# A change to a kernel

A Trainium2 kernel in raw Bass. Each change is traced through the code before it is run; then its result is given, and at the end why.

## The inputs

From the reference program:

~~~python
D_MODEL = 1024
BATCH = 1
SEQ = 2048
DEPTH = 2
CHUNK = 64
HEAD_DIM = 64
RMS_EPS = 1e-6
ATTN_SCALE = HEAD_DIM ** -0.5
A_HEADS = 4
A_V_DIM = 2 * HEAD_DIM
A_QK = A_HEADS * 2 * HEAD_DIM
A_WIDTH = A_HEADS * A_V_DIM
A_Q_BLOCK = 128
B_HEADS = 8
B_KV_HEADS = 2
B_GROUP = B_HEADS // B_KV_HEADS
B_WIDTH = B_HEADS * HEAD_DIM
B_KV = B_KV_HEADS * HEAD_DIM
WINDOW = 128
WINDOW_CHUNKS = WINDOW // CHUNK
T5_BUCKETS = 32
T5_MAX_DIST = 128
C_HEADS = 16
C_WIDTH = C_HEADS * HEAD_DIM
C_LEFT_CHUNKS = 8
C_BAND = (C_LEFT_CHUNKS + 1) * CHUNK
C_REL_CLIP = 128
EVEN_SIZES = (A_QK, A_QK, A_WIDTH, A_WIDTH, B_WIDTH, B_KV, B_KV, B_WIDTH)
EVEN_IN = 2 * A_QK + 2 * A_WIDTH + 2 * B_WIDTH + 2 * B_KV
EVEN_OUT = A_WIDTH + B_WIDTH
ODD_IN = 4 * C_WIDTH
N_EVEN = (DEPTH + 1) // 2
N_ODD = DEPTH // 2
kernel_name = 'chunk_causal_hybrid_diffattn_swa_chunkattn'
_drawn_inputs = setup_inputs
def setup_inputs(seed: int = 0) -> dict:
    key = jax.random.key(seed)
    ks = jax.random.split(key, 12)
    def nrm(k, shape, scale):
        return jax.random.normal(k, shape, jnp.float32) * scale
    return {
        'x': nrm(ks[0], (BATCH, SEQ, D_MODEL), 1.0),
        'norm_g': 1.0 + nrm(ks[1], (DEPTH, D_MODEL), 0.02),
        'final_g': 1.0 + nrm(ks[2], (D_MODEL,), 0.02),
        't5_table': nrm(ks[3], (T5_BUCKETS, A_HEADS + B_HEADS), 0.2),
        'w_in_even': nrm(ks[4], (N_EVEN, D_MODEL, EVEN_IN), D_MODEL ** -0.5),
        'w_out_even': nrm(ks[5], (N_EVEN, EVEN_OUT, D_MODEL), EVEN_OUT ** -0.5),
        'lam_params': nrm(ks[6], (N_EVEN, 4, HEAD_DIM), 0.1),
        'subln_g': 1.0 + nrm(ks[7], (N_EVEN, A_V_DIM), 0.02),
        'sinks': nrm(ks[8], (N_EVEN, B_HEADS), 0.5),
        'w_in_odd': nrm(ks[9], (N_ODD, D_MODEL, ODD_IN), D_MODEL ** -0.5),
        'w_out_odd': nrm(ks[10], (N_ODD, C_WIDTH, D_MODEL), C_WIDTH ** -0.5),
        'c_rel_bias': nrm(ks[11], (N_ODD, C_HEADS, 2 * C_REL_CLIP + 1), 0.2),
    }
def setup_inputs(seed=0):
    import zlib
    import numpy as np
    out = dict(_drawn_inputs(seed))
    spreads = {}
    factors = {'norm_g': 4.019, 'final_g': 7.758, 'subln_g': 8.0, 'sinks': 64.0, 'c_rel_bias': 7.612}
    for name, (base, spread) in spreads.items():
        noise = np.random.default_rng([zlib.crc32(name.encode()), seed]).standard_normal(out[name].shape)
        drawn = base * np.exp(spread * noise) if base else spread * noise
        out[name] = jnp.asarray(drawn.astype(out[name].dtype))
    for name, factor in factors.items():
        out[name] = (out[name] * factor).astype(out[name].dtype)
    return out
~~~

## The kernel

This version passes the check below. Parts that the changes do not touch are left out, as marked.

~~~python
from contextlib import ExitStack
import concourse.bass as bass
from concourse import mybir
F32 = mybir.dt.float32
F32R = mybir.dt.float32r
ALU = mybir.AluOpType
ACT = mybir.ActivationFunctionType
AX = mybir.AxisListType
P = 128
SEQ, D = 2048, 1024
KC = D // P
TILES = SEQ // P
BLK = 512
NBLK = SEQ // BLK
TPB = BLK // P
HD = 64
EPS = 1e-6
SCALE = HD ** -0.5
A_HEADS, B_HEADS, B_GROUP, C_HEADS = 4, 8, 4, 16
# ... lines 20 to 24 left out
NEAR = 2 * P
REL = 383
SLAB = 256
WMAX = 320
# ... lines 29 to 51 left out
class Stage:
    def __init__(self, nc, ctx, name, before=None):
        self.nc, self.ctx, self.name, self.before = nc, ctx, name, before
        self.semaphores = []
    def clear_before(self, eng):
        for sem in self.before.semaphores if self.before else []:
            eng.sem_clear(sem)
    def sb(self, name, shape, dt=F32):
        return self.ctx.enter_context(self.nc.sbuf_tensor(f"{self.name}_{name}", shape, dt))
    def ps(self, name, shape):
        return self.ctx.enter_context(self.nc.psum_tensor(f"{self.name}_{name}", shape, F32))
    def sem(self, name):
        self.semaphores.append(self.ctx.enter_context(self.nc.semaphore(f"{self.name}_{name}")))
        return self.semaphores[-1]
    def sems(self, name, n):
        return [self.sem(f"{name}{i}") for i in range(n)]
def prepare(nc, before, keep, src, scr):
    with ExitStack() as ctx:
        st = Stage(nc, ctx, "prep", before)
# ... lines 71 to 77 left out
        row_a = st.sb("row_a", [A_HEADS, REL])
# ... lines 79 to 81 left out
        loaded, stored = st.sem("loaded"), st.sem("stored")
# ... lines 83 to 85 left out
        def _(sp):
# ... lines 87 to 91 left out
            sp.dma_start(lam_sb[:, :, :], src["lam_params"].partition_broadcast(P)[:, 0]).then_inc(loaded, 16)
            sp.dma_start(keep["sink"][:, :], src["sinks"].partition_broadcast(P)[:, 0]).then_inc(loaded, 16)
            sp.wait_ge(rows_set, 3)
            sp.dma_start(scr["row_a"], row_a[:, :]).then_inc(stored, 16)
            sp.dma_start(scr["row_b"], row_b[:, :]).then_inc(stored, 16)
            sp.dma_start(scr["row_c"], row_c[:, :]).then_inc(stored, 16)
            sp.wait_ge(stored, 48)
        @block.gpsimd
        def _(pool):
            st.clear_before(pool)
            nc.gpsimd.memset(keep["ident"][:, :], 0.0).then_inc(ident_set, 1)
# ... lines 103 to 105 left out
            nc.gpsimd.memset(keep["flip"][:, :], 0.0).then_inc(ident_set, 1)
# ... lines 107 to 114 left out
        def _(dve):
# ... lines 116 to 120 left out
            dve.wait_ge(loaded, 96)
# ... lines 122 to 130 left out
            nc.vector.tensor_scalar(row_a[:, :], row_a[:, :], tab_a[:, far:far + 1], -1.0, ALU.subtract, ALU.mult).then_inc(rows_set, 1)
            nc.vector.tensor_scalar(row_b[:, :], row_b[:, :], -1.0, None, ALU.mult).then_inc(rows_set, 1)
            nc.vector.tensor_scalar(row_c[:, :], row_c[:, :], tab_c[:, 0:1], -1.0, ALU.subtract, ALU.mult).then_inc(rows_set, 1)
            link(nc.vector.tensor_scalar(keep["sink"][:, :], keep["sink"][:, :], -1.0, None, ALU.mult))
            nc.vector.tensor_scalar(keep["sub_g"][:, :], sub_g[:, :], 1.0 - LAM_INIT, None, ALU.mult)
            dve.wait_ge(exps_set, 1)
# ... lines 137 to 143 stand in the diff
        h_lo = st.sb("h_lo", [P, KC, SEQ], F32R)
        w_raw = st.sb("w_raw", [P, KC * WMAX])
        w_hi = st.sb("w_hi", [P, 2, KC * WMAX], F32R)
        w_lo = st.sb("w_lo", [P, 2, KC * WMAX], F32R)
        hi_out = st.sb("hi_out", [P, 2, BLK], F32R)
        lo_out = st.sb("lo_out", [P, 2, BLK], F32R)
# ... lines 150 to 152 left out
        g_sb = st.sb("g", [P, D])
        ssq, mean, root, inv = (st.sb(x, [P, TILES]) for x in ("ssq", "mean", "root", "inv"))
        turned = [st.ps(f"turned{i}", [P, KC, P]) for i in range(2)]
        acc = [st.ps(f"acc{i}", [P, BLK]) for i in range(4)]
        g_loaded = st.sem("g_loaded")
        x_buf = [x_sb[:, 0, :], x_sb[:, 1, :], f_out[:, :, :].rearrange("p a b -> p (a b)")]
        x_loaded = st.sems("x_loaded", 3)
# ... lines 160 to 166 stand in the diff
        w_v = w_dram.rearrange("(c p) n -> p c n", p=P)
        x_v = x_dram.rearrange("(t p) d -> t p d", p=P)
        groups = []
        for factor, turns, col, col_step, row, row_step, n in qk:
            groups.append((turns, [(("qk", factor), [(col + j * SLAB, col_step, min(SLAB, n * P - j * SLAB))],
# ... lines 172 to 202 left out
        def act_unit(act, slab, v, du_, k, turn):
            kind, parts, _ = slab
            buf = v % 2
            act.wait_ge(mm_done, v + 1 + du_ * turn)
            if v >= 2:
                act.wait_ge(dve_done, v - 1 + du_ * turn)
                act.wait_ge(stored_a[buf], 16 * (v // 2) + 8 * du_ * turn)
            ps = acc[v % 4]
            if kind[0] == "qk":
                nc.scalar.activation(hi_out[:, buf, :], ps[:, :], ACT.Copy, scale=kind[1]).then_inc(act_done, 1)
            elif kind == "gate":
                nc.scalar.activation(sig[:, buf, :], ps[:, :], ACT.Sigmoid).then_inc(act_done, 1)
            else:
                n = sum(p[2] for p in parts) // 2
                nc.scalar.activation(f_out[:, buf, 0:n], ps[:, 0:n], ACT.Copy).then_inc(act_done, 1)
        def dve_unit(dve, slab, v, du_, k, turn):
            kind, parts, _ = slab
            buf = v % 2
            dve.wait_ge(act_done, v + 1 + du_ * turn)
            if v >= 2:
                dve.wait_ge(stored_a[buf], 16 * (v // 2) + 8 * du_ * turn)
                dve.wait_ge(stored_b[buf], 16 * (v // 2) + 8 * du_ * turn)
            ps = acc[v % 4]
            if kind[0] == "qk":
                nc.vector.scalar_tensor_tensor(out=lo_out[:, buf, :], in0=ps[:, :], scalar=kind[1], in1=hi_out[:, buf, :].bitcast(F32),
                                               op0=ALU.mult, op1=ALU.subtract).then_inc(dve_done, 1)
            elif kind == "gate":
                nc.vector.tensor_tensor(f_out[:, buf, :], ps[:, :], sig[:, buf, :], ALU.mult).then_inc(dve_done, 1)
            else:
                n = sum(p[2] for p in parts) // 2
                nc.vector.tensor_copy(f_out[:, buf, n:2 * n], ps[:, n:2 * n]).then_inc(dve_done, 1)
        @block.gpsimd
        def _(pool):
            st.clear_before(pool)
            def body(slab, s, ds_, u, du_, turn, before):
# ... lines 238 to 240 left out
                at = 0
                for first, step, width in slab[1]:
                    pool.dma_start(w_raw[:, 0:KC * n].rearrange("p (c n) -> p c n", c=KC)[:, :, at:at + width],
                                   w_v[:, :, bass.ds(first + step * turn, width)]).then_inc(w_loaded, 16 * (2 // len(slab[1])))
# ... lines 245 to 247 left out
                if s >= 2:
                    pool.wait_ge(mm_done, u - before + du_ * turn)
                pool.wait_ge(w_loaded, 32 * (s + 1) + 32 * ds_ * turn)
                stand(pool, held_pool)
                nc.gpsimd.tensor_copy(w_hi[:, s % 2, 0:KC * n], w_raw[:, 0:KC * n]).then_inc(w_hi_done, 1)
                pool.wait_ge(w_hi_done, s + 1 + ds_ * turn)
                nc.gpsimd.tensor_tensor(w_lo[:, s % 2, 0:KC * n], w_raw[:, 0:KC * n], w_hi[:, s % 2, 0:KC * n].bitcast(F32),
                                        ALU.subtract).then_inc(w_lo_done, 1)
            each_slab(pool, body)
        @block.sync
        def _(sp):
            if norm:
                sp.dma_start(g_sb[:, :], g_dram.partition_broadcast(P)).then_inc(g_loaded, 16)
            def store(slab, v, du_, k, turn):
                kind, parts, (row, row_step) = slab
                buf = v % 2
                if kind[0] == "qk":
                    chunks = parts[0][2] // P
                    b, c = divmod(k, chunks)
                    rows = bass.ds(row + c * P + row_step * turn, P)
                    sp.wait_ge(act_done, v + 1 + du_ * turn)
                    sp.dma_start(qh[rows, b * BLK:(b + 1) * BLK], hi_out[:, buf, :].bitcast(F32)).then_inc(stored_a[buf], 16)
                    sp.wait_ge(dve_done, v + 1 + du_ * turn)
                    sp.dma_start(ql[rows, b * BLK:(b + 1) * BLK], lo_out[:, buf, :].bitcast(F32)).then_inc(stored_b[buf], 16)
                elif kind == "gate":
                    b, c = divmod(k, 2)
                    rows = bass.ds(row + c * P + row_step * turn, P)
                    sp.wait_ge(dve_done, v + 1 + du_ * turn)
                    for part, sem in enumerate((stored_a[buf], stored_b[buf])):
                        at = part * BLK // 2
                        sp.dma_start(gt[rows, b * BLK + at:b * BLK + at + BLK // 2], f_out[:, buf, at:at + BLK // 2]).then_inc(sem, 16)
                else:
                    n = sum(p[2] for p in parts) // 2
                    sp.wait_ge(dve_done, v + 1 + du_ * turn)
                    for part, sem in enumerate((stored_a[buf], stored_b[buf])):
                        sp.dma_start(v_dram[k * P:(k + 1) * P, bass.ds(row + part * n + row_step * turn, n)],
                                     f_out[:, buf, part * n:(part + 1) * n]).then_inc(sem, 16)
            for t in range(TILES):
# ... lines 286 to 295 stand in the diff
                    for k in range(units_of(slab)):
                        store(slab, u + k, du_, k, turn)
            each_slab(sp, body)
            for sem in stored_a + stored_b:
                sp.wait_ge(sem, 16 * (total_units // 2))
        @block.scalar
        def _(act):
            first = groups[0][1][0]
# ... lines 304 to 310 left out
            act.wait_ge(w_loaded, 32)
            nc.scalar.activation(w_hi[:, 0, 0:n], w_raw[:, 0:n], ACT.Copy).then_inc(w_hi_done, 1)
            for t in range(TILES + 1):
                if norm and t < TILES:
                    act.wait_ge(mean_done, t + 1)
                    nc.scalar.activation(root[:, t:t + 1], mean[:, t:t + 1], ACT.Sqrt).then_inc(root_done, 1)
                    if t + 1 < TILES:
                        square(t + 1)
# ... lines 319 to 327 stand in the diff
                        act_unit(act, slab, u + k, du_, k, turn)
            each_slab(act, body)
        @block.vector
        def _(dve):
            first = groups[0][1][0]
# ... lines 333 to 344 left out
            for t in range(TILES + 1):
                if norm and t < TILES:
# ... lines 347 to 349 left out
                    nc.vector.scalar_tensor_tensor(out=x_buf[t % 3], in0=x_buf[t % 3], scalar=inv[:, t:t + 1],
                                                   in1=g_sb[:, :], op0=ALU.mult, op1=ALU.mult).then_inc(xn_done, 1)
                    if t + 1 < TILES:
                        mean_square(t + 1)
                if t == 0:
                    dve.wait_ge(w_hi_done, 1)
                    nc.vector.tensor_tensor(w_lo[:, 0, 0:n], w_raw[:, 0:n], w_hi[:, 0, 0:n].bitcast(F32), ALU.subtract).then_inc(w_lo_done, 1)
                if t >= 1:
# ... lines 358 to 366 stand in the diff
                        dve_unit(dve, slab, u + k, du_, k, turn)
            each_slab(dve, body)
        @block.tensor
        def _(pe):
            def transposes(t):
                if norm:
                    pe.wait_ge(xn_done, t + 1)
                else:
                    pe.wait_ge(x_loaded[t % 3], 16 * (t // 3 + 1))
                if t >= 2:
                    pe.wait_ge(h_lo_done, t - 1)
                for c in range(KC):
                    last = nc.tensor.transpose(turned[t % 2][:, c, :], x_buf[t % 3][:, c * P:(c + 1) * P], keep["ident"][:, :])
                last.then_inc(turned_done, 1)
            def body(slab, s, ds_, u, du_, turn, before):
                kind, parts, _ = slab
                n = sum(p[2] for p in parts)
# ... lines 384 to 392 stand in the diff
                    if v >= 4:
# ... lines 394 to 399 stand in the diff
                            if kind == "v":
                                last = nc.tensor.matmul(acc[v % 4][:, 0:n], ht[:, c, k * P:(k + 1) * P], wt[:, half, c * n:(c + 1) * n], **flags)
                            else:
                                b, cc = divmod(k, n // P)
                                last = nc.tensor.matmul(acc[v % 4][:, :], wt[:, half, c * n + cc * P:c * n + (cc + 1) * P],
                                                        ht[:, c, b * BLK:(b + 1) * BLK], **flags)
# ... lines 406 to 414 stand in the diff
        k_sb = [[st.sb(f"k{b}{m}", [P, SEQ], F32R) for m in range(2)] for b in range(2)]
        q_sb = [[[st.sb(f"q{b}{m}{s}", [P, SEQ], F32R) for s in range(2)] for m in range(2)] for b in range(2)]
        v_sb = st.sb("v", [P, 2, TILES, P])
        bias = st.sb("bias", [P, A_HEADS, BLK])
        prob = [[st.sb(f"prob{b}{m}", [P, SEQ]) for m in range(2)] for b in range(2)]
        prob_t = st.sb("prob_t", [P, 2, SEQ])
        bias_raw = prob[1][1][:, 0:A_HEADS * NEAR].rearrange("p (h j) -> p h j", h=A_HEADS)
# ... lines 422 to 434 left out
        head_loaded = [st.sems(f"head_loaded{b}_", NBLK) for b in range(2)]
        bias_loaded, flipped, bias_made, mask_set, chain = (st.sem(x) for x in ("bias_loaded", "flipped", "bias_made", "mask_set", "chain"))
        qk_done, max_done, exp_done, diff_done, turned_done, prob_t_done, pv_done, out_done, sq_done = (
            st.sem(x) for x in ("qk_done", "max_done", "exp_done", "diff_done", "turned_done", "prob_t_done", "pv_done", "out_done", "sq_done"))
        mean_done, root_done, norm_done, norm_turned, norm_out, stored = (
            st.sem(x) for x in ("mean_done", "root_done", "norm_done", "norm_turned", "norm_out", "stored"))
# ... lines 441 to 443 left out
        part = 0
        for g, (h, i) in enumerate(steps):
            for m in range(2):
# ... lines 447 to 449 left out
                for end in cuts:
                    parts[g, m].append((part, at, end - at))
                    at = end
                    part += 1
        turns = {}
        group = 0
        for g, (h, i) in enumerate(steps):
            turns[g] = []
            for at in range(0, i + 1, TPB):
                turns[g].append((group, at, min(TPB, i + 1 - at)))
                group += 1
        G = len(steps)
# ... lines 462 to 469 stand in the diff
                    sp.wait_ge(pv_done, TILES * (h - 1))
                for n in range(NBLK):
                    cols = slice(n * BLK, (n + 1) * BLK)
                    loaded = head_loaded[b][n]
                    for m in range(2):
                        q_at = (2 * h + m) * HD
                        k_at = A_W + q_at
                        for part_, at, other in ((scr["qh"], 0, HD), (scr["ql"], HD, 0)):
                            sp.dma_start(k_sb[b][m][at:at + HD, cols].bitcast(F32), part_[k_at:k_at + HD, cols]).then_inc(loaded, 16)
                            sp.dma_start(q_sb[b][m][0][at:at + HD, cols].bitcast(F32), part_[q_at:q_at + HD, cols]).then_inc(loaded, 16)
                            sp.dma_start(q_sb[b][m][1][other:other + HD, cols].bitcast(F32), part_[q_at:q_at + HD, cols]).then_inc(loaded, 16)
                    sp.dma_start(v_sb[:, b, n * TPB:(n + 1) * TPB, :],
                                 scr["v0"][cols, h * P:(h + 1) * P].rearrange("(t p) c -> p t c", p=P)).then_inc(loaded, 16)
            for h in range(A_HEADS):
                sp.wait_ge(norm_out, NBLK * (h + 1))
                sp.dma_start(scr["ot"][h * P:(h + 1) * P, :], prob[h // 2][h % 2][:, :]).then_inc(stored, 16)
            sp.wait_ge(stored, 16 * A_HEADS)
        @block.gpsimd
        def _(pool):
            st.clear_before(pool)
            nc.gpsimd.memset(bias[:, :, 0:BLK - NEAR], 0.0).then_inc(mask_set, 1)
            pool.wait_ge(mask_set, 1)
            pool.wait_ge(bias_made, A_HEADS // 2)
            nc.gpsimd.memset(bias[0:HD, :, BLK - HD:BLK], MASKED).then_inc(mask_set, 1)
        @block.tensor
        def _(pe):
            def qk(g, m, k):
# ... lines 497 to 499 left out
                if m == 0 and k == 0 and i % TPB == 0:
                    pe.wait_ge(head_loaded[h % 2][i // TPB], 16 * LOADS * (h // 2 + 1))
                n, at, tiles = parts[g, m][k]
# ... lines 503 to 509 left out
            def transposes(g, k):
                if k >= len(turns[g]):
                    return
                n, at, tiles = turns[g][k]
                pe.wait_ge(diff_done, n + 1)
                if n >= 2:
                    pe.wait_ge(prob_t_done, n - 1)
                for t in range(tiles):
                    last = nc.tensor.transpose(turned[n % 2][:, t * P:(t + 1) * P], prob[g % 2][0][:, (at + t) * P:(at + t + 1) * P], keep["ident"][:, :])
                last.then_inc(turned_done, 1)
            def pv(g, k):
# ... lines 521 to 523 left out
                n, at, tiles = turns[g][k]
                pe.wait_ge(prob_t_done, n + 1)
                if k == 0 and g >= 1:
                    pe.wait_ge(out_done, g)
                for t in range(at, at + tiles):
# ... lines 529 to 535 stand in the diff
            for g in range(G + 2):
                for k in range(NBLK if g < G else 0):
                    qk(g, 0, k)
                for k in range(NBLK if g >= 2 else 0):
# ... lines 540 to 544 left out
            for n in range(A_HEADS * NBLK):
                pe.wait_ge(norm_done, TPB * (n + 1))
# ... lines 547 to 552 left out
        def _(dve):
# ... lines 554 to 558 left out
            def maxima(g, m):
# ... lines 560 to 572 left out
                n, at, tiles = parts[g, m][-1]
# ... lines 574 to 577 left out
            def difference(g):
# ... lines 579 to 585 left out
                for n, at, tiles in turns[g]:
                    cols = slice(at * P, (at + tiles) * P)
# ... lines 588 to 613 left out
        def _(act):
# ... lines 615 to 625 left out
            def leave(g):
                if g >= 2:
                    act.wait_ge(pv_done, g - 1)
                for n, at, tiles in turns[g]:
                    act.wait_ge(turned_done, n + 1)
                    nc.scalar.activation(prob_t[:, g % 2, at * P:(at + tiles) * P], turned[n % 2][:, 0:tiles * P], ACT.Copy).then_inc(prob_t_done, 1)
# ... lines 632 to 646 left out
            nc.scalar.activation(root[:, :], mean[:, :], ACT.Sqrt).then_inc(root_done, 1)
            for n in range(A_HEADS * NBLK):
                h, b = divmod(n, NBLK)
                act.wait_ge(norm_turned, n + 1)
# ... lines 651 to 657 stand in the diff
        q_sb = [[st.sb(f"q{b}{s}", [P, SEQ], F32R) for s in range(2)] for b in range(2)]
        v_sb = st.sb("v", [P, 2, TILES, HD])
        WIDE = (back + 1) * P
        SPARE = 1 if sinks else 0
        bias_all = st.sb("bias_all", [P, heads, NEAR + SPARE])
        bias_raw = st.sb("bias_raw", [P, heads, NEAR])
# ... lines 664 to 673 left out
        HALVES = 2
        HALF = SEQ // HALVES
        head_loaded = [st.sems(f"head_loaded{b}_", HALVES) for b in range(2)]
        bias_loaded, flipped, bias_made, bias_masked, bias_set, chain = (
            st.sem(x) for x in ("bias_loaded", "flipped", "bias_made", "bias_masked", "bias_set", "chain"))
        qk_done, max_done, exp_done, zero_set, scaled, turned_done, prob_t_done, pv_done, o_done = (
            st.sem(x) for x in ("qk_done", "max_done", "exp_done", "zero_set", "scaled", "turned_done", "prob_t_done", "pv_done", "o_done"))
        stored = st.sems("stored", 2)
# ... lines 682 to 688 stand in the diff
        MASKS = 4 if sinks else 3
        PERIOD = 2 * TILES
        G = heads * TILES
        BLOCKS = PERIOD // TPB
# ... lines 693 to 699 left out
                step(G + k, 0)
        def width(k):
            return min(k % TILES, back) + 1
# ... lines 703 to 710 stand in the diff
                cols_v = bass.ds(h // group * HD + 2 * HD * turn, HD)
# ... lines 712 to 723 stand in the diff
                    n = h * NBLK + b
                    sp.wait_ge(o_done, n + 1 + BLOCKS * turn)
                    sp.dma_start(scr["ot"][rows, b * BLK:(b + 1) * BLK], o_out[:, n % 2, :]).then_inc(stored[n % 2], 16)
# ... lines 727 to 740 left out
            for b in range(2):
                sp.wait_ge(stored[b], 16 * heads * NBLK // 2)
        @block.gpsimd
        def _(pool):
# ... lines 745 to 753 left out
            pool.wait_ge(bias_made, heads // 2)
# ... lines 755 to 760 left out
            def pick(h, turn):
                if h >= 2 or not isinstance(turn, int):
                    pool.wait_ge(max_done, TILES * (h - 1) + PERIOD * turn)
                stand(pool, held_pool)
                nc.gpsimd.tensor_copy(bias[:, h % 2, WIDE - NEAR:WIDE + SPARE], bias_all[:, bass.ds(h + 2 * turn, 1), :]).then_inc(bias_set, 1)
            def weights(turn):
                cols = bass.ds(turn * W_PART, W_PART)
# ... lines 768 to 782 left out
            pool.wait_ge(w_lo_done, heads // 2)
        @block.tensor
        def _(pe):
            def step(k, turn):
                first = isinstance(turn, int)
                base = PERIOD * turn
                if k < G:
                    b, i, w = k // TILES % 2, k % TILES, width(k)
                    if i * P % HALF == 0:
                        pe.wait_ge(head_loaded[b][i * P // HALF], 16 * LOADS * (1 + turn))
                    if k >= 2 or not first:
                        pe.wait_ge(max_done if sinks else exp_done, k - 1 + base)
# ... lines 795 to 812 left out
                if k >= LAG_V or not first:
# ... lines 814 to 816 left out
                    if j % TPB == 0 and (n >= 2 or not first):
                        pe.wait_ge(o_done, n - 1 + BLOCKS * turn)
                    w = width(j)
                    for t in range(w):
                        tile = j % TILES - w + 1 + t
# ... lines 822 to 828 stand in the diff
                bank = turned[:, n % 2 * BLK:(n % 2 + 1) * BLK]
                nc.tensor.matmul(bank, keep["flip"][:, :], bias_raw[:, 2 * n:2 * n + 2, :], start=True, stop=True).then_inc(flipped, 1)
            pe.wait_ge(bias_made, heads // 2)
            if sinks:
# ... lines 833 to 835 left out
        def _(dve):
            for n in range(heads // 2):
                dve.wait_ge(flipped, n + 1)
                bank = turned[:, n % 2 * BLK:(n % 2 + 1) * BLK]
                nc.vector.tensor_copy(bias_all[:, 2 * n:2 * n + 2, 0:NEAR], bank.rearrange("p (h j) -> p h j", h=2)).then_inc(bias_made, 1)
# ... lines 841 to 846 left out
            def step(k, turn):
                first = isinstance(turn, int)
                base = PERIOD * turn
                def link(ins):
                    count["n"] += 1
                    ins.then_inc(chain, 1)
                    dve.wait_ge(chain, count["n"] + LINKS * (turn - 1 if not first else 0))
                if k < G:
                    b, i, w, j = k // TILES % 2, k % TILES, width(k), k % 4
                    s_ps = logits[k % 2]
                    if i == 0:
                        dve.wait_ge(bias_set, k // TILES + 1 + 2 * turn)
# ... lines 859 to 884 left out
        def _(act):
            def step(k, turn):
                first = isinstance(turn, int)
# ... lines 888 to 914 left out
def output(nc, before, name, keep, scr, x_dram, w_hi, w_lo, y_dram, norm_dram, gain_dram):
    with ExitStack() as ctx:
        st = Stage(nc, ctx, name, before)
        o_sb = st.sb("o", [P, 2, KC, BLK])
        g_sb = st.sb("g", [P, 2, KC, BLK])
# ... lines 920 to 924 left out
        gain = st.sb("gain", [P, D])
        ssq, mean, root, inv = (st.sb(x, [P, TILES]) for x in ("ssq", "mean", "root", "inv"))
        acc = [st.ps(f"acc{i}", [P, BLK]) for i in range(4)]
# ... lines 928 to 933 stand in the diff
        gt = scr["gt"].rearrange("(c p) t -> p c t", p=P)
        x_v, y_v, n_v = (None if d is None else d.rearrange("(t p) d -> t p d", p=P) for d in (x_dram, y_dram, norm_dram))
        block = ctx.enter_context(nc.Block())
        @block.gpsimd
        def _(pool):
            st.clear_before(pool)
        @block.sync
        def _(sp):
            def load_block(b):
# ... lines 943 to 950 stand in the diff
                sp.dma_start(x_sb[:, t % 2, :], x_v[t]).then_inc(x_loaded[t % 2], 16)
            load_block(0)
            load_x(0)
# ... lines 954 to 966 left out
            for s in n_stored + (y_stored if y_v is not None else []):
                sp.wait_ge(s, 16 * TILES // 2)
        @block.scalar
        def _(act):
            def hi(t):
# ... lines 972 to 975 left out
                nc.scalar.activation(m_hi[:, t % 2, :, :], o_sb[:, t // TPB % 2, :, tokens], ACT.Copy).then_inc(hi_done, 1)
# ... lines 977 to 987 left out
        def _(dve):
            links = [0]
            def link(ins):
                links[0] += 1
# ... lines 992 to 1000 stand in the diff
                dve.wait_ge(hi_done, t + 1)
                nc.vector.tensor_tensor(m_lo[:, t % 2, :, :], m, m_hi[:, t % 2, :, :].bitcast(F32), ALU.subtract).then_inc(lo_done, 1)
            split(0)
            dve.wait_ge(gain_loaded, 16)
            for t in range(TILES):
# ... lines 1006 to 1012 left out
                for half in range(2):
                    u = 2 * t + half
                    dve.wait_ge(mm_done, u + 1)
                    cols = slice(half * BLK, (half + 1) * BLK)
                    nc.vector.tensor_tensor(y_sb[:, t % 2, cols], acc[u % 4][:, :], x_sb[:, t % 2, cols], ALU.add).then_inc(y_done, 1)
# ... lines 1018 to 1040 left out
A_W = A_HEADS * 2 * HD
# ... lines 1042 to 1046 left out
def trunk(nc, src, out):
    scr = {name: nc.dram_tensor(f"scr_{name}", shape, dt, kind="Internal").ap() for name, shape, dt in (
        ("qh", (2 * C_W, SEQ), F32), ("ql", (2 * C_W, SEQ), F32), ("gt", (D, SEQ), F32), ("ot", (D, SEQ), F32),
        ("v0", (SEQ, A_W + B_KV), F32), ("v1", (SEQ, C_W), F32), ("x1", (SEQ, D), F32), ("xn", (SEQ, D), F32),
        ("row_a", (A_HEADS, REL), F32), ("row_b", (B_HEADS, REL), F32), ("row_c", (C_HEADS, REL), F32))}
# ... lines 1052 to 1062 stand in the diff
                        v_cols=[(1, [([(2 * A_W, 0, WMAX)], (0, 0)),
                                     ([(2 * A_W + WMAX, 0, A_W - WMAX), (BV_COL, 0, B_KV)], (WMAX, 0))])],
                        qh=scr["qh"], ql=scr["ql"], gt=scr["gt"], v_dram=scr["v0"])
        stage = diff_attn(nc, stage, keep, scr)
# ... lines 1067 to 1075 stand in the diff
                        qh=scr["qh"], ql=scr["ql"], gt=scr["gt"], v_dram=scr["v1"])
# ... lines 1077 to 1083 stand in the diff
def kernel(**inputs):
    import numpy as np
    import concourse.bacc as bacc
    from concourse.bass_utils import run_bass_kernel_spmd
    nc = bacc.Bacc("TRN2", target_bir_lowering=False, num_devices=1)
    arrays = {f"in_{name}": np.ascontiguousarray(inputs[name]) for name in NAMES}
    src = {name: nc.dram_tensor(f"in_{name}", arrays[f"in_{name}"].shape, F32, kind="ExternalInput").ap() for name in NAMES}
# ... lines 1091 to 1094 left out
~~~

## The check

Each version is built for the chip and then run in the instruction-level simulator with its race detector on. The run must end, and the outputs must be finite and agree with the reference within bounds. A version can fail by a data race, a semaphore race, a deadlock, NaN or inf, wrong values, a read of memory that it has not written, or a refusal by the build. The simulator fills memory that was never written with NaN and refuses most reads of bytes that still belong to an earlier tile. The race detector takes semaphore waits and drains, with what follows from them, as order. Queue order serves between TensorE's matmuls and transposes, except in the row-tile case below; on another engine it does not order a compute instruction's write after an earlier compute instruction's read, whatever the distance. It also counts as data races, when nothing orders them, two engines on one PSUM bank and 32-partition quadrant, reads included; two matmuls from different row tiles of one tiling mode into one bank and quadrant; and two Pool instructions in which different Q7 cores both read or both write the same 16 partitions, the cores being counted from each operand's start partition. A wait on an engine's compute instruction covers its earlier compute instructions. Most reads of SBUF or PSUM bytes last written under another tensor's name are refused, padding included.

## Change 1, to the kernel above

~~~diff
--- before.py
+++ after.py
@@ -137,7 +137,7 @@
             link(nc.vector.tensor_tensor(keep["nlam"][:, :], edots[:, 1:2], edots[:, 0:1], ALU.subtract))
             link(nc.vector.tensor_scalar(keep["nlam"][:, :], keep["nlam"][:, :], -LAM_INIT, None, ALU.add))
         return st
-def project(nc, before, name, keep, x_dram, g_dram, w_dram, qk, gates, v_cols, qh, ql, gt, v_dram):
+def project(nc, before, name, keep, x_dram, g_dram, w_dram, w_loaded, qk, gates, v_cols, qh, ql, gt, v_dram):
     with ExitStack() as ctx:
         st = Stage(nc, ctx, name, before)
         h_hi = st.sb("h_hi", [P, KC, SEQ], F32R)
@@ -160,7 +160,7 @@
         norm = g_dram is not None
         sq_done, mean_done, root_done, inv_done, xn_done, turned_done, h_hi_done, h_lo_done = (
             st.sem(x) for x in ("sq_done", "mean_done", "root_done", "inv_done", "xn_done", "turned_done", "h_hi_done", "h_lo_done"))
-        w_loaded, w_hi_done, w_lo_done = (st.sem(x) for x in ("w_loaded", "w_hi_done", "w_lo_done"))
+        w_hi_done, w_lo_done = (st.sem(x) for x in ("w_hi_done", "w_lo_done"))
         mm_done, act_done, dve_done = (st.sem(x) for x in ("mm_done", "act_done", "dve_done"))
         stored_a, stored_b = st.sems("stored_a", 2), st.sems("stored_b", 2)
         held_pool = st.sem("held_pool")
@@ -286,10 +286,9 @@
                 if t >= 3:
                     sp.wait_ge(turned_done, t - 2)
                 sp.dma_start(x_buf[t % 3], x_v[t]).then_inc(x_loaded[t % 3], 16)
-                if t >= TPB and t % TPB == 2:
-                    for k in range(t // TPB * 2 - 2, t // TPB * 2):
-                        store(groups[0][1][0], k, 0, k, 0)
-            for k in range(2 * NBLK - 2, 2 * NBLK):
+                if t >= 2 * TPB and t % 2 == 0:
+                    store(groups[0][1][0], t // 2 - TPB, 0, t // 2 - TPB, 0)
+            for k in range(2 * NBLK - TPB, 2 * NBLK):
                 store(groups[0][1][0], k, 0, k, 0)
             def body(slab, s, ds_, u, du_, turn, before):
                 if s > 0:
@@ -319,9 +318,10 @@
                 if t >= 1:
                     act.wait_ge(turned_done, t)
                     nc.scalar.activation(h_hi[:, :, (t - 1) * P:t * P], turned[(t - 1) % 2][:, :, :], ACT.Copy).then_inc(h_hi_done, 1)
-                if t >= TPB and t % TPB == 0:
-                    for k in range(t // TPB * 2 - 2, t // TPB * 2):
-                        act_unit(act, first, k, 0, k, 0)
+                if t > TPB and t % 2 == 0:
+                    act_unit(act, first, t // 2 - 3, 0, t // 2 - 3, 0)
+            for k in range(TILES // 2 - 2, 2 * NBLK):
+                act_unit(act, first, k, 0, k, 0)
             def body(slab, s, ds_, u, du_, turn, before):
                 if s > 0:
                     for k in range(units_of(slab)):
@@ -358,9 +358,10 @@
                     dve.wait_ge(h_hi_done, t)
                     hi = h_hi[:, :, (t - 1) * P:t * P].bitcast(F32)
                     nc.vector.tensor_tensor(h_lo[:, :, (t - 1) * P:t * P], turned[(t - 1) % 2][:, :, :], hi, ALU.subtract).then_inc(h_lo_done, 1)
-                if t >= TPB and t % TPB == 0:
-                    for k in range(t // TPB * 2 - 2, t // TPB * 2):
-                        dve_unit(dve, first, k, 0, k, 0)
+                if t > TPB and t % 2 == 0:
+                    dve_unit(dve, first, t // 2 - 3, 0, t // 2 - 3, 0)
+            for k in range(TILES // 2 - 2, 2 * NBLK):
+                dve_unit(dve, first, k, 0, k, 0)
             def body(slab, s, ds_, u, du_, turn, before):
                 if s > 0:
                     for k in range(units_of(slab)):
@@ -384,9 +385,10 @@
                 half = s % 2
                 for k in range(units_of(slab)):
                     v = u + k
+                    if v == 0 and s == 0:
+                        for t in range(TPB):
+                            transposes(t)
                     if s == 0 and k % 2 == 0:
-                        for t in range(k // 2 * TPB, (k // 2 + 1) * TPB):
-                            transposes(t)
                         pe.wait_ge(h_lo_done, (k // 2 + 1) * TPB)
                     if k == 0:
                         pe.wait_ge(w_lo_done, s + 1 + ds_ * turn)
@@ -394,6 +396,8 @@
                         pe.wait_ge(dve_done, v - 3 + du_ * turn)
                     step = 0
                     for c in range(KC):
+                        if s == 0 and c % (KC // 2) == 1 and TPB + 2 * k < TILES:
+                            transposes(TPB + 2 * k + c // (KC // 2))
                         for wt, ht in ((w_hi, h_hi), (w_hi, h_lo), (w_lo, h_hi)):
                             flags = dict(start=step == 0, stop=step == 3 * KC - 1)
                             step += 1
@@ -406,9 +410,9 @@
                     last.then_inc(mm_done, 1)
             each_slab(pe, body)
         return st
-def toeplitz(row_dram, head):
-    one = row_dram[head:head + 1, 0:1]
-    return bass.AP(tensor=one.tensor, offset=one.offset, ap=[[1, P], [1, NEAR]])
+def toeplitz(row_dram, heads):
+    one = row_dram[0:1, 0:1]
+    return bass.AP(tensor=one.tensor, offset=one.offset, ap=[[1, P], [REL, heads], [1, NEAR]])
 def diff_attn(nc, before, keep, scr):
     with ExitStack() as ctx:
         st = Stage(nc, ctx, "a", before)
@@ -462,8 +466,7 @@
         block = ctx.enter_context(nc.Block())
         @block.sync
         def _(sp):
-            for h in range(A_HEADS):
-                sp.dma_start(bias_raw[:, h, :], toeplitz(scr["row_a"], h)).then_inc(bias_loaded, 16)
+            sp.dma_start(bias_raw, toeplitz(scr["row_a"], A_HEADS)).then_inc(bias_loaded, 16)
             for h in range(A_HEADS):
                 b = h % 2
                 if h >= 2:
@@ -529,7 +532,7 @@
                     last = nc.tensor.matmul(o_ps[:, :], prob_t[:, g % 2, t * P:(t + 1) * P], v_sb[:, h % 2, t, :], start=t == 0, stop=t == i)
                 if k == len(turns[g]) - 1:
                     last.then_inc(pv_done, 1)
-            pe.wait_ge(bias_loaded, 16 * A_HEADS)
+            pe.wait_ge(bias_loaded, 16)
             for n in range(A_HEADS // 2):
                 nc.tensor.matmul(turned[n % 2][:, :], keep["flip"][:, :], bias_raw[:, 2 * n:2 * n + 2, :], start=True, stop=True).then_inc(flipped, 1)
             pe.wait_ge(bias_made, A_HEADS // 2)
@@ -651,7 +654,7 @@
                 nc.scalar.activation(prob[h // 2][h % 2][:, b * BLK:(b + 1) * BLK], turned[n % 2][:, :], ACT.Copy,
                                      scale=keep["sub_g"][:, 0:1]).then_inc(norm_out, 1)
         return st
-def band_attn(nc, before, name, keep, scr, heads, back, q_row, k_row, group, v_dram, bias_row, o_row, sinks, w_dram, w_hi, w_lo):
+def band_attn(nc, before, name, keep, scr, heads, back, q_row, k_row, group, v_dram, bias_row, o_row, sinks, w_dram, w_loaded, w_hi, w_lo):
     with ExitStack() as ctx:
         st = Stage(nc, ctx, name, before)
         k_sb = [st.sb(f"k{b}", [P, SEQ], F32R) for b in range(2)]
@@ -682,7 +685,7 @@
         held_pool, held_dve = st.sem("held_pool"), st.sem("held_dve")
         W_PART = D // (heads // 2)
         w_raw = st.sb("w_raw", [P, KC, W_PART])
-        w_loaded, w_hi_done, w_lo_done = (st.sem(x) for x in ("w_loaded", "w_hi_done", "w_lo_done"))
+        w_hi_done, w_lo_done = (st.sem(x) for x in ("w_hi_done", "w_lo_done"))
         w_v = w_dram.rearrange("(c p) n -> p c n", p=P)
         LOADS = 7
         LAG_T, LAG_V = 3, 4
@@ -703,8 +706,7 @@
         block = ctx.enter_context(nc.Block())
         @block.sync
         def _(sp):
-            for h in range(heads):
-                sp.dma_start(bias_raw[:, h, :], toeplitz(scr[bias_row], h)).then_inc(bias_loaded, 16)
+            sp.dma_start(bias_raw[:, :, :], toeplitz(scr[bias_row], heads)).then_inc(bias_loaded, 16)
             def load(h, b, turn):
                 rows_q = bass.ds(q_row + h * HD + 2 * HD * turn, HD)
                 rows_k = bass.ds(k_row + h // group * HD + 2 * HD * turn, HD)
@@ -712,12 +714,17 @@
                 for n in range(HALVES):
                     cols = slice(n * HALF, (n + 1) * HALF)
                     loaded = head_loaded[b][n]
+                    keys = h % group < 2
                     for part, at, other in ((scr["qh"], 0, HD), (scr["ql"], HD, 0)):
-                        sp.dma_start(k_sb[b][at:at + HD, cols].bitcast(F32), part[rows_k, cols]).then_inc(loaded, 16)
+                        if keys:
+                            sp.dma_start(k_sb[b][at:at + HD, cols].bitcast(F32), part[rows_k, cols]).then_inc(loaded, 16)
                         sp.dma_start(q_sb[b][0][at:at + HD, cols].bitcast(F32), part[rows_q, cols]).then_inc(loaded, 16)
                         sp.dma_start(q_sb[b][1][other:other + HD, cols].bitcast(F32), part[rows_q, cols]).then_inc(loaded, 16)
-                    sp.dma_start(v_sb[:, b, n * HALF // P:(n + 1) * HALF // P, :],
-                                 v_dram[cols, cols_v].rearrange("(t p) c -> p t c", p=P)).then_inc(loaded, 16)
+                    if keys:
+                        sp.dma_start(v_sb[:, b, n * HALF // P:(n + 1) * HALF // P, :],
+                                     v_dram[cols, cols_v].rearrange("(t p) c -> p t c", p=P)).then_inc(loaded, 16)
+                    else:
+                        sp.sem_inc(loaded, 16 * 3)
             def store(h, turn):
                 rows = bass.ds(o_row + h * HD + 2 * HD * turn, HD)
                 for b in range(NBLK):
@@ -822,7 +829,7 @@
                         last = nc.tensor.matmul(o_ps[n % 2][:, j % TPB * P:(j % TPB + 1) * P], v_sb[:, j // TILES % 2, tile, :],
                                                 prob_t[:, j % 2, t * P:(t + 1) * P], start=t == 0, stop=t == w - 1)
                     last.then_inc(pv_done, 1)
-            pe.wait_ge(bias_loaded, 16 * heads)
+            pe.wait_ge(bias_loaded, 16)
             for n in range(heads // 2):
                 if n >= 2:
                     pe.wait_ge(bias_made, n - 1)
@@ -928,6 +935,7 @@
         junk = st.ps("junk", [P, D])
         gain_loaded = st.sem("gain_loaded")
         blk_loaded, x_loaded, y_stored, n_stored = (st.sems(x, 2) for x in ("blk_loaded", "x_loaded", "y_stored", "n_stored"))
+        tile_loaded = st.sems("tile_loaded", TPB)
         mixed, hi_done, lo_done, mm_done, y_done = (st.sem(x) for x in ("mixed", "hi_done", "lo_done", "mm_done", "y_done"))
         sq_done, mean_done, root_done, inv_done, normed = (st.sem(x) for x in ("sq_done", "mean_done", "root_done", "inv_done", "normed"))
         ot = scr["ot"].rearrange("(c p) t -> p c t", p=P)
@@ -943,8 +951,9 @@
                 if b >= 2:
                     sp.wait_ge(mixed, TPB * (b - 1))
                     sp.wait_ge(lo_done, TPB * (b - 1))
-                for buf, part in ((o_sb, ot), (g_sb, gt)):
-                    sp.dma_start(buf[:, b % 2, :, :], part[:, :, b * BLK:(b + 1) * BLK]).then_inc(blk_loaded[b % 2], 16)
+                for at, n, loaded in [(i * P, P, tile_loaded[i]) for i in range(TPB)] if b == 0 else [(0, BLK, blk_loaded[b % 2])]:
+                    for buf, part in ((o_sb, ot), (g_sb, gt)):
+                        sp.dma_start(buf[:, b % 2, :, at:at + n], part[:, :, b * BLK + at:b * BLK + at + n]).then_inc(loaded, 16)
             def load_x(t):
                 if t >= 2:
                     sp.wait_ge(y_done, 2 * (t - 1))
@@ -992,9 +1001,11 @@
                 ins.then_inc(inv_done, 1)
                 dve.wait_ge(inv_done, links[0])
             def split(t):
-                if t % TPB == 0:
-                    b = t // TPB
-                    dve.wait_ge(blk_loaded[b % 2], 32 * (b // 2 + 1))
+                b = t // TPB
+                if b == 0:
+                    dve.wait_ge(tile_loaded[t], 32)
+                elif t % TPB == 0:
+                    dve.wait_ge(blk_loaded[b % 2], 32 * ((b + 1) // 2))
                 tokens = slice(t % TPB * P, (t % TPB + 1) * P)
                 m = o_sb[:, t // TPB % 2, :, tokens]
                 nc.vector.tensor_tensor(m, m, g_sb[:, t // TPB % 2, :, tokens], ALU.mult).then_inc(mixed, 1)
@@ -1052,11 +1063,12 @@
     with ExitStack() as ctx:
         keep = {name: ctx.enter_context(nc.sbuf_tensor(f"keep_{name}", shape, F32)) for name, shape in (
             ("ident", [P, P]), ("flip", [P, P]), ("sink", [P, B_HEADS]), ("sub_g", [P, 1]), ("nlam", [P, 1]))}
+        w_loaded = [ctx.enter_context(nc.semaphore(f"w_loaded{i}")) for i in range(4)]
         x, norm_g = src["x"][0], src["norm_g"]
         stage = prepare(nc, None, keep, src, scr)
         def out_weights(name):
             return [mid.enter_context(nc.sbuf_tensor(f"{name}_{part}", [P, KC, D], F32R)) for part in ("hi", "lo")]
-        stage = project(nc, stage, "p0", keep, x, norm_g[0], src["w_in_even"][0],
+        stage = project(nc, stage, "p0", keep, x, norm_g[0], src["w_in_even"][0], w_loaded[0],
                         qk=[(-SCALE, 1, 0, 0, 0, 0, 4), (1.0, 1, A_W, 0, A_W, 0, 4), (-SCALE, 1, 4 * A_W, 0, 2 * A_W, 0, 4),
                             (1.0, 1, BK_COL, 0, 3 * A_W, 0, 1)],
                         gates=[(2, 3 * A_W, BG_COL - 3 * A_W, 0, A_W, 4)],
@@ -1067,9 +1079,9 @@
         with ExitStack() as mid:
             w_hi, w_lo = out_weights("w_out0")
             stage = band_attn(nc, stage, "b", keep, scr, B_HEADS, 1, 2 * A_W, 3 * A_W, B_GROUP, scr["v0"][:, A_W:], "row_b", A_W, True,
-                              src["w_out_even"][0], w_hi, w_lo)
+                              src["w_out_even"][0], w_loaded[1], w_hi, w_lo)
             stage = output(nc, stage, "o0", keep, scr, x, w_hi, w_lo, scr["x1"], scr["xn"], norm_g[1])
-        stage = project(nc, stage, "p1", keep, scr["xn"], None, src["w_in_odd"][0],
+        stage = project(nc, stage, "p1", keep, scr["xn"], None, src["w_in_odd"][0], w_loaded[2],
                         qk=[(-SCALE, 1, 0, 0, 0, 0, 4), (-SCALE, 1, 2 * SLAB, 0, 2 * SLAB, 0, 4), (1.0, 2, C_W, 2 * SLAB, C_W, 2 * SLAB, 4)],
                         gates=[(2, 3 * C_W, 2 * SLAB, 0, 2 * SLAB, 4)],
                         v_cols=[(2, [([(2 * C_W, 2 * SLAB, SLAB)], (0, 2 * SLAB)), ([(2 * C_W + SLAB, 2 * SLAB, SLAB)], (SLAB, 2 * SLAB))])],
@@ -1077,7 +1089,7 @@
         with ExitStack() as mid:
             w_hi, w_lo = out_weights("w_out1")
             stage = band_attn(nc, stage, "c", keep, scr, C_HEADS, 4, 0, C_W, 1, scr["v1"], "row_c", 0, False,
-                              src["w_out_odd"][0], w_hi, w_lo)
+                              src["w_out_odd"][0], w_loaded[3], w_hi, w_lo)
             stage = output(nc, stage, "o1", keep, scr, scr["x1"], w_hi, w_lo, None, out, src["final_g"])
 NAMES = ("x", "norm_g", "final_g", "t5_table", "w_in_even", "w_out_even", "lam_params",
          "subln_g", "sinks", "w_in_odd", "w_out_odd", "c_rel_bias")
~~~

### Trace

1. The diff in order.
- `project` takes `w_loaded` as a parameter and its own stage semaphore goes; `band_attn` likewise; `trunk` makes four, one per caller.
- SP `store` for slab 0: one unit at each even `t >= 8`, the last four after the loop.
- ACT and DVE slab 0: unit `t // 2 - 3` at even `t > 4`, then units 6 and 7.
- PE slab 0: transposes 0 to 3 first, then two per unit inside the accumulation (`turned`, `acc`).
- `toeplitz` covers all heads in one DMA; PE waits `bias_loaded` at 16 in both attention stages.
- `band_attn` `load`: K and V are loaded only if `h % group < 2`, else `sem_inc(loaded, 48)`.
- `output`: block 0 is loaded per tile on `tile_loaded`; the `blk_loaded` targets shift.

2. `w_loaded`. Does any stage inherit a count? The four semaphores go to p0, b, p1 and c, one each, so each starts at zero and `act.wait_ge(w_loaded, 32)` keeps its meaning. They leave `Stage.semaphores`, so `clear_before` no longer clears them, and no later stage waits on them. The positional order matches: `w_dram, w_loaded, qk=` in `project`, `w_dram, w_loaded, w_hi, w_lo` in `band_attn`. Semaphores increase by four per `output`, and `trunk`'s four are now held through every stage; the allocator is not printed.

3. PE coverage in slab 0. It has 2 chunks × 4 blocks = 8 units. Transposes 0..3 precede unit 0. `c % (KC // 2) == 1` holds at c = 1 and 5, giving tiles 4+2k and 5+2k while 4+2k < 16: unit 0 has 4, 5; unit 3 has 10, 11; unit 5 has 14, 15. Unit 2 waits `h_lo_done` 8 with tiles to 7 issued; unit 4 waits 12 with tiles to 11; unit 6 waits 16 with tiles to 15. No wait asks for a tile not yet issued.

4. Does the interleaving upset accumulation? `turned` is two tiles of two banks, `acc` four of one bank: eight disjoint banks. The Trainium skill's PSUM page limits what `first_mm` clears to the output's bank and quadrants, so a transpose cannot touch the open `acc` group. `last` inside `transposes` is local, so `last.then_inc(mm_done, 1)` still rides on a matmul. `transposes(t)` waits `h_lo_done` t-1, meaning `h_lo` for tile t-2 is out; that DVE step itself waited for `h_hi_done`. Both readers of `turned[t % 2]` are finished.

5. Deadlock, first trips. Unit 0 contains transposes(5), needing `xn_done` 6 and `h_lo_done` 4. DVE gives them at t=5 and t=4, before its unit 0 at t=6. ACT at t=6 waits `turned_done` 6, raised inside unit 0, then `mm_done` 1. PE unit 1 needs `xn_done` 7 and 8: DVE at t=6 does xn(6) before `dve_unit(0)`, and t=7 has no unit. SP loads tile 8 after `turned_done` 6, then stores unit 0, which needs `dve_done` 1 from DVE t=6; that needed tiles up to 7 only. Tile 9 follows, with `turned_done` 7 from unit 1.

6. Middle trip. At t=10 ACT runs unit 2: `mm_done` 3, `dve_done` 1, `stored_a[0]` 16. The store of unit 0 was issued at SP t=8. Unit 2 on PE needs xn(9), DVE t=9; its `mean_square(10)` needs tile 10, which SP loads after `turned_done` 8 before storing unit 1. PE's `h_lo_done` 8 comes at DVE t=8 before `dve_unit(1)`. No cycle.

7. Last trips. ACT t=14 is unit 4, needing `stored_a[0]` 32: unit 2 is stored at SP t=12, after `dve_done` 3 (DVE t=10). ACT t=16 is unit 5, needing `stored_a[1]` 32: unit 3 is stored at SP t=14, after DVE t=12. Unit 5 needs xn(15), DVE t=15; tile 15 waits `turned_done` 13, from unit 4. Units 6 and 7 wait on stores of 4 and 5, which SP issues after its loop in order 4..7. Stores 0..3 in the loop plus 4..7 make eight. In p1, PE waits `x_loaded` instead; tile 9 still waits store 0, available at DVE t=6.

8. New overlap: can `h_hi`/`h_lo` writes meet matmul reads? During unit 0 PE reads columns 0..511; tile 4 writes 512..639. During units 4 and 5 reads are 1024..1535, tiles 12..15 write from 1536. Disjoint. `acc[v % 4]` still waits `dve_done` v-3, and x_buf slot reuse still waits `turned_done` t-2.

9. `toeplitz`: pattern [1,128],[383,heads],[1,256] matches [P, heads, 256]. The largest index is (heads-1)·383+127+255 = within heads·383 by one. The old per-head origin was head·383, identical. One DMA yields 16, matching both waits. Its 128·heads short runs are at most 2048, far from the DMA page's 65,535 per engine.

10. K/V reuse. For group 1, `h % 1` is 0, so C loads all. For B, heads 0,1 load KV head 0 into buffers 0,1; heads 2,3 use the same buffers and same KV head; 4,5 reload; 6,7 reuse. The SP call site is left out, but with `rows_k` adding `2 * HD * turn`, B could only be right with the real `h` and turn 0; a rolled turn would name absent KV rows. Count: full 7·16 = 112; reduced 4·16 + 48 = 112. Could the immediate 48 let PE pass early? The increment total reaches the target only when all four Q DMAs have given 16 each, so the wait needs every one. The earlier K and V landing was covered by PE's own head 0 and 1 waits. The increment stands after the same unseen SP wait that guarded the DMAs.

11. `output`. Block 0: tiles 0..3 each receive o and g, 32 on `tile_loaded[t]`; split(t) waits 32. Block 1: sem 1 at 32·1. Block 2: sem 0 at 32·(3//2) = 32, its first use. Block 3: sem 1 at 32·(4//2) = 64. All exact. DVE multiplies tile 0 while DMAs fill tiles 1..3, in other token columns. ACT's wait in `hi` is left out.

12. Weighing. No fault was traced. The riskiest new access is tile 9 onward circling through SP stores, units and transposes; it closes because unit 0 needs only transposes 4 and 5 and `dve_unit(0)` precedes SP's store at t=8. Second is the reused K/V, closed by 4·16 + 48 = 112. What remains is the legality of `sp.sem_inc` with 48 and unseen waits. The forecast is a pass.

Verdict before the run: it passes the check (chance of passing: 84 in 100).

### Result

The version passed the check.

## Why change 1 passed

A near version failed with a semaphore race:

~~~text
SemaphoreRace: DVE (I-13244) waits for semaphore $185 o0_blk_loaded0 >= 32, which can be met by SP (I-12997) (incremented it to 16), SP (I-12998) (incremented it to 32) and also by SP (I-13003) (incremented it to 112), SP (I-13004) (incremented it to 128): on hardware the wait may pass after either.
~~~

From that version to this one (the hunks that bear on the fault; 8 others are left out):

~~~diff
--- before.py
+++ after.py
@@ -931,7 +936,7 @@
         gain_loaded = st.sem("gain_loaded")
         blk_loaded, x_loaded, y_stored, n_stored = (st.sems(x, 2) for x in ("blk_loaded", "x_loaded", "y_stored", "n_stored"))
+        tile_loaded = st.sems("tile_loaded", TPB)
         mixed, hi_done, lo_done, mm_done, y_done = (st.sem(x) for x in ("mixed", "hi_done", "lo_done", "mm_done", "y_done"))
         sq_done, mean_done, root_done, inv_done, normed = (st.sem(x) for x in ("sq_done", "mean_done", "root_done", "inv_done", "normed"))
-        PIECES = TPB
         ot = scr["ot"].rearrange("(c p) t -> p c t", p=P)
         gt = scr["gt"].rearrange("(c p) t -> p c t", p=P)
@@ -947,8 +952,7 @@
                     sp.wait_ge(mixed, TPB * (b - 1))
                     sp.wait_ge(lo_done, TPB * (b - 1))
-                n = BLK // PIECES if b == 0 else BLK
-                for at in range(0, BLK, n):
+                for at, n, loaded in [(i * P, P, tile_loaded[i]) for i in range(TPB)] if b == 0 else [(0, BLK, blk_loaded[b % 2])]:
                     for buf, part in ((o_sb, ot), (g_sb, gt)):
-                        sp.dma_start(buf[:, b % 2, :, at:at + n], part[:, :, b * BLK + at:b * BLK + at + n]).then_inc(blk_loaded[b % 2], 16)
+                        sp.dma_start(buf[:, b % 2, :, at:at + n], part[:, :, b * BLK + at:b * BLK + at + n]).then_inc(loaded, 16)
             def load_x(t):
                 if t >= 2:
@@ -1000,7 +1004,7 @@
                 b = t // TPB
                 if b == 0:
-                    dve.wait_ge(blk_loaded[0], 32 * (t + 1))
+                    dve.wait_ge(tile_loaded[t], 32)
                 elif t % TPB == 0:
-                    dve.wait_ge(blk_loaded[b % 2], 32 * (b // 2 + (1 if b % 2 else PIECES)))
+                    dve.wait_ge(blk_loaded[b % 2], 32 * ((b + 1) // 2))
                 tokens = slice(t % TPB * P, (t % TPB + 1) * P)
                 m = o_sb[:, t // TPB % 2, :, tokens]
~~~

The easiest place to break was the per-tile load of block 0 in `output`: eight DMAs, an `o_sb` and a `g_sb` part for each of four tiles, in flight with no wait between them. The near version put all eight on `blk_loaded[b % 2]` and waited `32 * (t + 1)`. Its message says `o0_blk_loaded0 >= 32` can be met by the increments to 16 and 32, and also by those to 112 and 128. Eight times 16 is 128, so the latter are likely the last tile's pair. A count of 32 did not show that tile 0 had landed.

This version gives each tile `tile_loaded[i]`. Two DMAs of 16 each feed it and `dve.wait_ge(tile_loaded[t], 32)` asks for their whole sum, so only that pair can satisfy it. `blk_loaded[0]` then starts with block 2 and `32 * ((b + 1) // 2)` gives 32, 32, 64 for blocks 1, 2, 3. Block 3 is issued only after `sp.wait_ge(mixed, TPB * (b - 1))`, which follows block 1's wait.

The message states the rule. The Trainium skill's DMA page gives its cause: the engines of a DMA finish independently, so two in flight on one semaphore can fill each other's count. The near version on a chip is not run.

The trace in hindsight. The forecast was right. Step 11 covers the deciding place and its values recount: 32 per tile, then 32, 32 and 64. It calls them "All exact" without asking whether other DMAs could meet the count, which is the near version's fault, and step 12 ranks the SP, PE and DVE circle and the K/V reuse as the risks instead. Steps 3 to 8 recount: units 0 to 5 carry tiles 4 to 15, and stores 0 to 3 plus 4 to 7 make eight. Step 10's view of the call site and its unseen SP wait rest on left-out lines, as do step 2's allocator and step 11's `hi` wait. The pass settles for the checker the doubt over `sp.sem_inc(loaded, 16 * 3)`; it settles nothing for a chip.

To carry over. When one load is cut into several DMAs that are waited on piece by piece, check that each partial wait has a semaphore fed only by its own piece, or that every increment it does not count is ordered after the wait or after the increments it counts; a correct running total on a shared semaphore does not by itself show which piece landed.
